# A change to a kernel

A Trainium2 kernel in Tile for eight cores. Each change is traced through the code before it is run; then its result is given, and at the end why.

## The inputs

From the reference program:

~~~python
D_MODEL = 1024
BATCH = 1
SEQ = 512
DEPTH = 2
CTX_LEN = 256
GRID_W = 64
N_MIXERS = 2
N_CONV_LAYERS = (DEPTH + 1) // 2
N_RET_LAYERS = DEPTH // 2
CONV_WIDTH = 31
RET_HEADS = 4
RET_DK = D_MODEL // RET_HEADS
RET_DV = D_MODEL // RET_HEADS
RET_QK = RET_HEADS * RET_DK
RET_V = RET_HEADS * RET_DV
RET_IN = 2 * RET_QK + 3 * RET_V
RET_CHUNK = 128
FFN_DIM = ((8 * D_MODEL // 3 + 127) // 128) * 128
FFN_CONV_WIDTH = 3
ROPE_BASE = 10000.0
NORM_EPS = 1e-6
GN_EPS = 1e-5
kernel_name = "hybrid_conformer_retention_dit"
_drawn_inputs = setup_float32
def setup_float32(seed: int = 0) -> dict:
    key = jax.random.key(0)
    ks = jax.random.split(key, 32)
    f32 = jnp.float32
    d, f = D_MODEL, FFN_DIM
    na, nb = N_CONV_LAYERS, N_RET_LAYERS
    def nrm(k, shape, scale):
        return jax.random.normal(k, shape, f32) * scale
    base_decay = jnp.asarray(np.log(-np.log(1.0 - 2.0 ** (-5.0 - np.arange(RET_HEADS)))), dtype=f32)
    return {
        "x": nrm(ks[0], (BATCH, SEQ, d), 1.0),
        "c": nrm(ks[1], (BATCH, d), 1.0),
        "ctx": nrm(ks[2], (BATCH, CTX_LEN, d), 1.0),
        "c_ctx": nrm(ks[3], (d,), 1.0),
        "ada_w": nrm(ks[4], (DEPTH, d, 6 * d), 0.5 * d ** -0.5),
        "ada_b": nrm(ks[5], (DEPTH, 6 * d), 0.01),
        "norm1_g": 1.0 + nrm(ks[6], (DEPTH, d), 0.02),
        "norm2_g": 1.0 + nrm(ks[7], (DEPTH, d), 0.02),
        "conv_pw1_w": nrm(ks[8], (na, d, 2 * d), d ** -0.5),
        "conv_pw1_b": nrm(ks[9], (na, 2 * d), 0.01),
        "conv_dw_w": nrm(ks[10], (na, CONV_WIDTH, d), CONV_WIDTH ** -0.5),
        "conv_dw_b": nrm(ks[11], (na, d), 0.01),
        "conv_ln_g": 1.0 + nrm(ks[12], (na, d), 0.02),
        "conv_ln_b": nrm(ks[13], (na, d), 0.01),
        "conv_pw2_w": nrm(ks[14], (na, d, d), d ** -0.5),
        "conv_pw2_b": nrm(ks[15], (na, d), 0.01),
        "ret_w_in": nrm(ks[16], (nb, d, RET_IN), d ** -0.5),
        "ret_w_out": nrm(ks[17], (nb, RET_V, d), RET_V ** -0.5),
        "ret_decay_f": base_decay[None, :] + nrm(ks[18], (nb, RET_HEADS), 0.01),
        "ret_decay_b": base_decay[None, :] + nrm(ks[19], (nb, RET_HEADS), 0.01),
        "ret_gn_f": 1.0 + nrm(ks[20], (nb, RET_V), 0.02),
        "ret_gn_b": 1.0 + nrm(ks[21], (nb, RET_V), 0.02),
        "ffn_w_in": nrm(ks[22], (DEPTH, d, 2 * f), d ** -0.5),
        "ffn_dw_w": nrm(ks[23], (DEPTH, FFN_CONV_WIDTH, f), FFN_CONV_WIDTH ** -0.5),
        "ffn_dw_b": nrm(ks[24], (DEPTH, f), 0.01),
        "ffn_w_out": nrm(ks[25], (DEPTH, f, d), f ** -0.5),
        "final_g": 1.0 + nrm(ks[26], (d,), 0.02),
    }
def setup_float32(seed=0):
    import zlib
    import numpy as np
    out = dict(_drawn_inputs(seed))
    spreads = {}
    factors = {'ada_b': 2.978,
     'norm1_g': 5.068,
     'norm2_g': 6.264,
     'conv_pw1_b': 8.0,
     'conv_dw_b': 8.0,
     'conv_ln_g': 8.0,
     'conv_ln_b': 8.0,
     'conv_pw2_b': 8.0,
     'ret_gn_f': 8.0,
     'ret_gn_b': 8.0,
     'ffn_dw_b': 8.0,
     'final_g': 2.792}
    for name, (base, spread) in spreads.items():
        noise = np.random.default_rng([zlib.crc32(name.encode()), seed]).standard_normal(out[name].shape)
        drawn = base * np.exp(spread * noise) if base else spread * noise
        out[name] = __import__('jax').numpy.asarray(drawn.astype(out[name].dtype))
    for name, factor in factors.items():
        out[name] = (out[name] * factor).astype(out[name].dtype)
    return out
def setup_inputs():
    return {k: jnp.asarray(v).astype(jnp.bfloat16) for k, v in setup_float32(0).items()}
~~~

## The kernel

This version passes the check below.

~~~python
import numpy as np
import concourse.bass as bass
from concourse import mybir
from concourse.libnrt import PhysicalAddress, get_dma_mask_from_physical
from concourse.kernels.custom_comms.subchip_allgather import plan
AX = ("core_a", "core_b", "hbm")
BF = mybir.dt.bfloat16
F32 = mybir.dt.float32
ACTF = mybir.ActivationFunctionType
OP = mybir.AluOpType
GROUPS = [list(range(8))]
NX, NC = 64, 32
NE = 448
TABW = NE + 512 + 4 + 4
def input_shard_spec():
    return {
        "x": (None, AX, None),
        "ctx": (None, AX, None),
        "conv_dw_w": (None, None, AX),
        "conv_dw_b": (None, AX),
        "ffn_dw_w": (None, None, AX),
        "ffn_dw_b": (None, AX),
    }
def _tables():
    import ml_dtypes
    bf = ml_dtypes.bfloat16
    ident = np.eye(128, dtype=np.float32)
    perm = np.zeros((128, 128), np.float32)
    for m in range(64):
        perm[m + 64, m] = -1.0
        perm[m, m + 64] = 1.0
    t = np.arange(512)
    pos = [(t // 64).astype(np.float32), (t % 64).astype(np.float32)]
    fr = 10000.0 ** (-np.arange(64, dtype=np.float32) / 64.0)
    fr = np.concatenate([fr, fr])[:, None]
    ib = np.concatenate([ident, perm], axis=1).astype(bf)
    rope = np.zeros((2, 128, 2048), np.float32)
    tab = np.zeros((8, 128, TABW), np.float32)
    j = np.arange(128)
    n = np.arange(NE)
    for s in range(2):
        tq = (64 * np.arange(8)[:, None] + 32 * s + np.arange(32)[None, :]).reshape(-1)
        rope[s, :, 0:512] = np.cos(fr * pos[s])
        rope[s, :, 512:1024] = np.sin(fr * pos[s])
        for d in range(2):
            rope[s, :, 1024 + 256 * d:1280 + 256 * d] = np.cos(fr * pos[d][tq])
            rope[s, :, 1536 + 256 * d:1792 + 256 * d] = np.sin(fr * pos[d][tq])
        for c in range(s, 8, 2):
            tab[c, :, :NE] = (64 * (n // 32 - 6) + 32 * s + n % 32)[None, :] - j[:, None]
            tab[c, :, NE:NE + 256] = tq + 1.0
            tab[c, :, NE + 256:NE + 512] = 512.0 - tq
            for q in range(2):
                tab[c, :, NE + 512 + q] = 255.0 - (j + 128 * q)
                tab[c, :, NE + 514 + q] = j + 128 * q
            tab[c, :, NE + 516 + c // 2] = 1.0
    return ib, rope.astype(bf), tab
def kernel(tc, ins, outs):
    nc = tc.nc
    ib_np, rope_np, tab_np = _tables()
    ib_d = nc.inline_tensor(ib_np, name="ibt")
    rope_d = nc.inline_tensor(rope_np, name="ropet")
    tab_d = nc.inline_tensor(tab_np, name="tabt")
    from contextlib import ExitStack
    with ExitStack() as es:
        cp = es.enter_context(tc.sbuf_pool(name="cst", bufs=1))
        wk = es.enter_context(tc.sbuf_pool(name="wrk", bufs=2))
        pp = es.enter_context(tc.psum_pool(name="psum", bufs=6))
        pq = es.enter_context(tc.psum_pool(name="psumq", bufs=2))
        with tc.manual_schedule(engines={mybir.EngineType.SP, mybir.EngineType.PE, mybir.EngineType.Activation, mybir.EngineType.DVE}):
            _body(tc, nc, ins, outs, cp, wk, pp, pq, ib_d, rope_d, tab_d)
def _body(tc, nc, ins, outs, cp, wk, pp, pq, ib_d, rope_d, tab_d):
    sy, ac, ve, gp, te = nc.sync, nc.scalar, nc.vector, nc.gpsimd, nc.tensor
    SHARE = {"adaB": "g5", "ada1": "g5", "fin1": "g5", "fin0": "g1", "hq": "g1", "adaA": "g2", "rope": "g2",
             "pw2": "g3", "rout": "g3", "rin": "g4", "oall": "g4", "diag": "g6", "pT": "g6",
             "pw1": "g7", "sg": "g7", "xrow": "g8", "orow": "g8", "tab": "g9", "ya": "g9"}
    for _b in range(2):
        for _f in range(3):
            SHARE[f"act1{_b}{_f}"] = f"act0{_b}{_f}"
            SHARE[f"aa1{_b}{_f}"] = f"aa0{_b}{_f}"
    def T(shape, dt, name):
        return cp.tile(list(shape), dt, name=name, tag=SHARE.get(name, name), bufs=1)
    def W(shape, dt, tag, bufs=1):
        return wk.tile(list(shape), dt, name=tag, tag=tag, bufs=bufs)
    def PS(shape, dt=F32):
        return pp.tile(list(shape), dt, name="ps", tag="ps")
    def PQ(shape, dt=F32):
        return pq.tile(list(shape), dt, name="pq", tag="pq")
    def xchg(dst, src, pat, mode="repeat"):
        with tc.collective(replica_groups=GROUPS, shared_outs=[dst], sems=1) as cc:
            (recv,) = cc.sems
            inc = cc.remote_dma_broadcast_einops(dst, src, remote_sem=recv, **{mode: pat})
            cc.wait_inc(recv, inc, acquire=[dst])
    def pair_x(dst, src):
        with tc.collective(replica_groups=GROUPS, shared_outs=[dst], sems=2) as cc:
            passed = cc.remote_sem_update_broadcast(cc.sems[1]).ins
            for arm in tc.SwitchCoreId([mybir.EngineType.Pool], n=128):
                me = arm.pa.phys
                (other,) = [w.dst for w in plan(2, 0)[me].writes if w.dst != me]
                pa = PhysicalAddress.from_phys(other)
                cc.remote_dma(dst, src, remote_sem=cc.sems[0], pid=pa.pnc, routing_id=pa.rid,
                              dma_engine_mask=get_dma_mask_from_physical(me, other))
            cc.wait_inc(cc.sems[0], 16, acquire=[dst])
            cc.wait_inc(cc.sems[1], passed.remote_sem_inc(), acquire=[dst])
    dum = T([1, 2], F32, "dum")
    ve.memset(dum[:], 1.0)
    def table(f):
        ac.activation(dum[:, 1:2], dum[:, 0:1], f)
    t2 = T([128, 128], BF, "t2")
    ve.memset(t2[:], 0.0)
    t2f = T([24, 128], BF, "t2f")
    ve.memset(t2f[:], 0.0)
    crow = T([16, 128], BF, "crow")
    ib = T([128, 256], BF, "ib")
    xrow = T([96, 1024], BF, "xrow")
    t1 = T([128, 128], BF, "t1")
    ac.dma_start(out=crow[0:8, :], in_=ins["c"][0, :].rearrange("(k f) -> k f", f=128))
    ac.dma_start(out=ib[:], in_=ib_d[:, :])
    ac.dma_start(out=crow[8:16, :], in_=ins["c_ctx"][:].rearrange("(k f) -> k f", f=128))
    table(ACTF.Silu)
    ident = ib[:, 0:128]
    perm = ib[:, 128:256]
    pid = sy.partition_id()
    ada = ins["ada_w"]
    adaA = T([128, 8, 256], BF, "adaA")
    adv = ada.rearrange("l (k p) n -> l p k n", p=128)
    def split(dst, src, n):
        K = 8
        for a in range(0, K, K // n):
            sy.dma_start(out=dst[:, a:a + K // n], in_=src[:, a:a + K // n])
    gp.dma_start(out=xrow[0:64, :], in_=ins["x"][0])
    split(adaA, adv[0][:, :, bass.ds(pid * 256, 256)], 2)
    ac.dma_start(out=xrow[64:96, :], in_=ins["ctx"][0])
    gp.dma_start(out=t1[0:96, :], in_=ins["ada_b"].rearrange("l (t f) -> (l t) f", f=128))
    gp.dma_start(out=t1[96:112, :], in_=ins["norm1_g"].rearrange("l (t f) -> (l t) f", f=128))
    gp.dma_start(out=t1[112:128, :], in_=ins["norm2_g"].rearrange("l (t f) -> (l t) f", f=128))
    gp.dma_start(out=t2[35:66, :], in_=ins["conv_dw_w"][0])
    gp.dma_start(out=t2[34:35, :], in_=ins["conv_dw_b"][:, :])
    pw1 = T([128, 8, 2, 128], BF, "pw1")
    pw1v = ins["conv_pw1_w"][0].rearrange("(k p) (g n) -> p k g n", p=128, g=2)
    for a in range(0, 8, 4):
        for g in (1, 0):
            sy.dma_start(out=pw1[:, a:a + 4, g, :], in_=pw1v[:, a:a + 4, g, bass.ds(pid * 128, 128)])
    sy.dma_start(out=t2[32:34, :], in_=ins["conv_pw1_b"][0].rearrange("(g n) -> g n", g=2)[:, bass.ds(pid * 128, 128)])
    sy.dma_start(out=t2[0:8, :], in_=ins["final_g"][:].rearrange("(t f) -> t f", f=128))
    sy.dma_start(out=t2[8:16, :], in_=ins["conv_ln_g"][0].rearrange("(t f) -> t f", f=128))
    sy.dma_start(out=t2[16:24, :], in_=ins["conv_ln_b"][0].rearrange("(t f) -> t f", f=128))
    sy.dma_start(out=t2[24:32, :], in_=ins["conv_pw2_b"][0].rearrange("(t f) -> t f", f=128))
    def load_t2f():
        for ft in range(3):
            w = 128 if ft < 2 else 96
            sy.dma_start(out=t2f[6 * ft:6 * ft + 6, 0:w], in_=ins["ffn_dw_w"].rearrange("l t f -> (l t) f")[:, 128 * ft:128 * ft + w])
            sy.dma_start(out=t2f[18 + 2 * ft:20 + 2 * ft, 0:w], in_=ins["ffn_dw_b"][:, 128 * ft:128 * ft + w])
    gt = T([1, 64], BF, "gt")
    ng = [0]
    def gate(ap):
        sy.dma_start(out=gt[0:1, 2 * ng[0]:2 * ng[0] + 2], in_=ap)
        ng[0] += 1
    pw2v = ins["conv_pw2_w"][0].rearrange("(k p) n -> p k n", p=128)
    def split2(dst, src):
        for a in range(8):
            for h in range(2):
                sy.dma_start(out=dst[:, a, 512 * h:512 * h + 512], in_=src[:, a, 512 * h:512 * h + 512])
    def load_fin(l):
        fin = T([128, 8, 2, 352], BF, f"fin{l}")
        v = ins["ffn_w_in"][l].rearrange("(k p) (g n) -> p k g n", p=128, g=2)
        for a in range(8):
            sy.dma_start(out=fin[:, a, :, :], in_=v[:, a, :, bass.ds(pid * 352, 352)])
        return fin
    def load_wout(l, fts, wo, rows=None):
        v = ins["ffn_w_out"][l].rearrange("(r f) n -> r f n", r=8)
        for ft in fts:
            m = 128 if ft < 2 else 96
            w = cp.tile([128, 8, 1024], BF, name=f"wout{l}_{ft}", tag=("woA", "woB", "g3")[ft], bufs=1)
            wo.append(w)
            load_wrows(l, ft, w, range(8) if rows is None else rows)
        return wo
    def load_wrows(l, ft, w, rows):
        m = 128 if ft < 2 else 96
        v = ins["ffn_w_out"][l].rearrange("(r f) n -> r f n", r=8)
        for r in rows:
            for h0, h1 in ((0, 512), (512, 1024)):
                sy.dma_start(out=w[0:m, r, h0:h1], in_=v[r, 128 * ft:128 * ft + m, h0:h1])
    ones = T([128, 128], BF, "ones")
    ve.memset(ones[:], 1.0 / 1024.0)
    ln16 = T([128, 1], F32, "ln16")
    ve.memset(ln16[:], -float(np.log(16.0)))
    ARS = ACTF.Abs_reciprocal_sqrt
    eps6 = T([128, 1], F32, "eps6")
    ve.memset(eps6[:], 1e-6)
    eps5 = T([128, 1], F32, "eps5")
    ve.memset(eps5[:], 1e-5)
    LT = [512, 256]
    NT = [NX, NC]
    ub = [T([128, LT[b] + 30], BF, f"u{b}") for b in range(2)]
    for b in range(2):
        ve.memset(ub[b][:, 0:15], 0.0)
        ve.memset(ub[b][:, LT[b] + 15:LT[b] + 30], 0.0)
    def bc2(ap, n):
        return ap.unsqueeze(2).to_broadcast([128, ap.shape[1], n])
    def bc1(ap, k):
        return ap.unsqueeze(1).to_broadcast([128, k, ap.shape[1]])
    csil = T([16, 128], BF, "csil")
    ac.activation(csil[:], crow[:], ACTF.Silu)
    table(ARS)
    pt = PQ([128, 128], BF)
    te.transpose(pt[:, 0:16], csil[:], ident[0:16, 0:16])
    cT = T([128, 2, 8], BF, "cT")
    ve.tensor_copy(cT[:], pt[:, 0:16].rearrange("p (a k) -> p a k", a=2))
    xT = [T([128, 8, NX], F32, "xTx"), T([128, 8, NC], F32, "xTc")]
    xp = []
    for half in range(2):
        pt = PS([128, 4, 96], BF)
        xp.append(pt)
        for q in range(4):
            k = 4 * half + q
            te.transpose(pt[:, q, :], xrow[:, 128 * k:128 * k + 128], ident[0:96, 0:96])
        ve.tensor_copy(xT[0][:, 4 * half:4 * half + 4, :], pt[:, :, 0:64])
    def mods_mm(aw, ntile):
        pm = PQ([128, ntile, 2])
        for k in range(8):
            for i in range(ntile):
                te.matmul(pm[:, i, :], aw[:, k, 128 * i:128 * i + 128], cT[:, :, k],
                          start=(i == 0 and k == 0), stop=(i == ntile - 1 and k == 7), skip_group_check=True)
        return pm
    def mods_x(pm, ntile, name):
        mm = T([128, ntile * 2], F32, name + "m")
        ve.tensor_copy(mm[:], pm[:].rearrange("p a b -> p (a b)"))
        ma = T([128, 8, ntile * 2], F32, name)
        xchg(ma[:], mm[:], "R p f -> S p R f")
        return ma
    def sq_half(b, h):
        n = NT[b]
        sq = W([128, 4, n], BF, f"sq{b}", 2)
        ac.activation(sq[:], xT[b][:, 4 * h:4 * h + 4], ACTF.Square)
        return sq
    def rms_mm(b, sqs):
        pm = PQ([128, NT[b]])
        for k in range(8):
            te.matmul(pm[:], ones[:], sqs[k // 4][:, k % 4, :], start=(k == 0), stop=(k == 7))
        return pm
    def rms_rs(b, pm):
        rs = W([128, NT[b]], F32, f"rs{b}")
        ac.activation(rs[:], pm[:], ARS, bias=eps6[:])
        return rs
    pmA = mods_mm(adaA, 2)
    modA = mods_x(pmA, 2, "modA")
    sq0 = [[sq_half(0, h) for h in range(2)]]
    for half in range(2):
        ve.tensor_copy(xT[1][:, 4 * half:4 * half + 4, :], xp[half][:, :, 64:96])
    sq0.append([sq_half(1, h) for h in range(2)])
    pm0 = [rms_mm(b, sq0[b]) for b in range(2)]
    rs0 = [rms_rs(b, pm0[b]) for b in range(2)]
    table(ACTF.Tanh)
    pt = PQ([128, 128], BF)
    te.transpose(pt[:], t1[:], ident)
    P1 = T([128, 128], F32, "P1")
    ve.tensor_copy(P1[:], pt[:])
    adab = [P1[:, 0:48], P1[:, 48:96]]
    n1g = [P1[:, 96:104], P1[:, 104:112]]
    n2g = [P1[:, 112:120], P1[:, 120:128]]
    def norm_mul(b, v):
        n = NT[b]
        t = W([128, 8, n], F32, f"nt{b}")
        for h in range(2):
            q = slice(4 * h, 4 * h + 4)
            ve.tensor_tensor(t[:, q], xT[b][:, q], v(q), OP.mult)
        return t
    def by_rs(b, rs):
        return lambda q: bc1(rs[:], 4)
    def by_A(b, A):
        return lambda q: bc2(A[:, q, b], NT[b])
    def gather(jobs, name):
        tiles = []
        for b, t, v, S, np_ in jobs:
            tiles.append(cp.tile([128, np_, 8 // np_, 8, NT[b]], BF, name=name + f"a{b}", tag=f"hall{b}", bufs=2))
        n_s = sum(jb[4] for jb in jobs)
        gets = []
        with tc.collective(replica_groups=GROUPS, shared_outs=[x[:] for x in tiles], sems=n_s) as cc:
            waits = []
            for (b, t, v, S, np_), ha in zip(jobs, tiles):
                n = NT[b]
                h = T([128, 8, n], BF, f"h{b}")
                w = 8 // np_
                for a in range(np_):
                    for hh_ in range(a * w // 4, (a * w + w) // 4):
                        q = slice(4 * hh_, 4 * hh_ + 4)
                        ve.tensor_tensor(t[:, q], t[:, q], v(q), OP.mult)
                        ve.tensor_tensor(h[:, q], t[:, q], bc2(S[:, q, b], n), OP.add)
                    sem = cc.sems[len(waits)]
                    inc = cc.remote_dma_broadcast_einops(ha[:, a], h[:, a * w:a * w + w], remote_sem=sem, repeat="R p k t -> S p k R t")
                    waits.append((sem, inc, ha[:, a]))
                gets.append(lambda k, ha=ha, w=w: ha[:, k // w, k % w])
            for sem, inc, ap in waits:
                cc.wait_inc(sem, inc, acquire=[ap])
        return gets
    t0 = [norm_mul(b, by_rs(b, rs0[b])) for b in range(2)]
    M0 = T([128, 48, 2], F32, "M0")
    A1 = [T([128, 8, 2], F32, f"A1_{l}") for l in range(2)]
    A2 = [T([128, 8, 2], F32, f"A2_{l}") for l in range(2)]
    ve.tensor_tensor(M0[:, 0:16, :], modA[:].rearrange("p r (i b) -> p (r i) b", b=2), bc2(adab[0][:, 0:16], 2), OP.add)
    ve.scalar_tensor_tensor(A1[0][:], M0[:, 8:16, :], 1.0, bc2(n1g[0], 2), OP.add, OP.mult)
    adaB = T([128, 8, 512], BF, "adaB")
    hA = gather([(b, t0[b], by_A(b, A1[0]), M0[:, 0:8, :], 2 - b) for b in range(2)], "n1_0")
    gate(hA[1](0)[0:1, 0, 0:2])
    split(adaB, adv[0][:, :, bass.ds(pid * 512 + 2048, 512)], 8)
    load_t2f()
    pw2 = T([128, 8, 1024], BF, "pw2")
    split2(pw2, pw2v)
    fin0 = load_fin(0)
    pt = PQ([128, 128], BF)
    te.transpose(pt[:], t2[:], ident)
    P2 = T([128, 128], F32, "P2")
    ve.tensor_copy(P2[:], pt[:])
    fing, lng, lnb, pw2b = P2[:, 0:8], P2[:, 8:16], P2[:, 16:24], P2[:, 24:32]
    pw1ba, pw1bg, dwb, dww = P2[:, 32:33], P2[:, 33:34], P2[:, 34:35], P2[:, 35:66]
    hbg = T([128, 1], F32, "hbg")
    ve.tensor_scalar(hbg[:], pw1bg, 0.5, None, OP.mult)
    diag = T([128, 31, 128], BF, "diag")
    for j in range(31):
        ve.tensor_scalar(diag[:, j, :], ident, dww[:, j:j + 1], None, OP.mult)
    def pw1f(b):
        n = LT[b]
        pg = PS([128, n])
        pa = PS([128, n])
        for hf in range(2):
            for g, p in ((1, pg), (0, pa)):
                for k in range(4 * hf, 4 * hf + 4):
                    te.matmul(p[:], pw1[:, k, g, :], hA[b](k), start=(k == 0), stop=(k == 7), skip_group_check=True)
        th = W([128, n], F32, f"xa{b}")
        ac.activation(th[:], pg[:], ACTF.Tanh, bias=hbg[:], scale=0.5)
        a2 = W([128, n], F32, f"nt{b}")
        ve.tensor_scalar(a2[:], pa[:], pw1ba, 0.5, OP.add, OP.mult)
        ve.scalar_tensor_tensor(ub[b][:, 15:15 + n], th[:], 1.0, a2[:], OP.add, OP.mult)
    pcs = {}
    def dwf(b, j0, j1):
        n = LT[b]
        if j0 == 0:
            pcs[b] = PS([128, n])
        for j in range(j0, j1):
            te.matmul(pcs[b][:], diag[:, j, :], ub[b][:, j:j + n], start=(j == 0), stop=(j == 30))
    def dwx(b):
        n = LT[b]
        u2 = T([128, n], BF, f"u2{b}")
        ve.tensor_scalar(u2[:], pcs[b][:], dwb, None, OP.add)
        uu = T([128, 8, NT[b]], BF, f"ua{b}")
        xchg(uu[:], u2[:], "R p (S t) -> S p R t", "rearrange")
        return uu
    def ln_mm(b, v):
        n = NT[b]
        pm = PQ([128, 2, n])
        sq = W([128, 8, n], BF, f"lsq{b}")
        ac.activation(sq[:], v[:], ACTF.Square)
        for k in range(8):
            te.matmul(pm[:, 0, :], ones[:], v[:, k, :], start=(k == 0), stop=False, skip_group_check=True)
        for k in range(8):
            te.matmul(pm[:, 1, :], ones[:], sq[:, k, :], start=False, stop=(k == 7), skip_group_check=True)
        m2 = W([128, n], F32, f"m2{b}")
        ac.activation(m2[:], pm[:, 0, :], ACTF.Square)
        return pm, m2
    def ln_a(b, v, pm, m2):
        n = NT[b]
        t = W([128, 8, n], F32, f"nt{b}")
        var = W([128, n], F32, f"var{b}")
        ve.tensor_tensor(var[:], pm[:, 1, :], m2[:], OP.subtract)
        ve.tensor_scalar(var[:], var[:], 0.0, None, OP.max)
        rs = W([128, n], F32, f"rs{b}")
        ac.activation(rs[:], var[:], ARS, bias=eps6[:])
        ve.tensor_tensor(t[:], v[:], bc1(pm[:, 0, :], 8), OP.subtract)
        ve.tensor_tensor(t[:], t[:], bc2(lng, n), OP.mult)
        return t, rs
    def ln_b(b, t, rs):
        n = NT[b]
        s = W([128, 8, n], BF, f"sl{b}")
        table(ACTF.Silu)
        for h in range(2):
            q = slice(4 * h, 4 * h + 4)
            ve.tensor_tensor(t[:, q], t[:, q], bc1(rs[:], 4), OP.mult)
            ve.tensor_tensor(t[:, q], t[:, q], bc2(lnb[:, q], n), OP.add)
            ac.activation(s[:, q], t[:, q], ACTF.Silu)
        return s
    def resid(b, po, M, off):
        for d in range(8):
            ve.scalar_tensor_tensor(xT[b][:, d, :], po[d // 4][:, d % 4, :], M[:, off + d, b:b + 1], xT[b][:, d, :], OP.mult, OP.add)
    def proj(b, s, w):
        n = NT[b]
        po = [PS([128, 4, n]) for _ in range(2)]
        for h in range(2):
            for d in range(8):
                for k in range(4 * h, 4 * h + 4):
                    te.matmul(po[d // 4][:, d % 4, :], w[:, k, 128 * d:128 * d + 128], s[:, k, :],
                              start=(h == 0 and d % 4 == 0 and k == 0), stop=(h == 1 and d % 4 == 3 and k == 7), skip_group_check=True)
        return po
    def projc(s, w):
        po = PQ([128, 8, NC])
        for d in range(8):
            for k in range(8):
                te.matmul(po[:, d, :], w[:, k, 128 * d:128 * d + 128], s[:, k, :],
                          start=(d == 0 and k == 0), stop=(d == 7 and k == 7), skip_group_check=True)
        return po
    def residc(po, M, off):
        for d in range(8):
            ve.scalar_tensor_tensor(xT[1][:, d, :], po[:, d, :], M[:, off + d, 1:2], xT[1][:, d, :], OP.mult, OP.add)
    pw1f(0)
    pw1f(1)
    pmB = mods_mm(adaB, 4)
    modB = mods_x(pmB, 4, "modB")
    table(ARS)
    ada1 = T([128, 8, 768], BF, "ada1")
    split(ada1, adv[1][:, :, bass.ds(pid * 768, 768)], 8)
    dwf(0, 0, 31)
    ve.tensor_tensor(M0[:, 16:48, :], modB[:].rearrange("p r (i b) -> p (r i) b", b=2), bc2(adab[0][:, 16:48], 2), OP.add)
    ve.scalar_tensor_tensor(A2[0][:], M0[:, 32:40, :], 1.0, bc2(n2g[0], 2), OP.add, OP.mult)
    for b in range(2):
        gb = W([128, 8], F32, "gb")
        ve.tensor_tensor(gb[:], M0[:, 16:24, b], pw2b, OP.mult)
        ve.tensor_tensor(xT[b][:], xT[b][:], bc2(gb[:], NT[b]), OP.add)
    pt = PQ([128, 128], BF)
    te.transpose(pt[:, 0:24], t2f[:], ident[0:24, 0:24])
    P3 = T([128, 24], F32, "P3")
    ve.tensor_copy(P3[:], pt[:, 0:24])
    ua0 = dwx(0)
    gate(ua0[0:1, 0, 0:2])
    tab = T([128, TABW], F32, "tab")
    for a in range(0, 128, 32):
        sy.dma_start(out=tab[a:a + 32, :], in_=tab_d[bass.ds(pid, 1), a:a + 32, :].rearrange("o p w -> (o p) w"))
    hh = pid // 2
    ss = pid % 2
    dec = T([128, 2, 4], BF, "dec")
    sy.dma_start(out=dec[:, 0, :], in_=ins["ret_decay_f"][0:1, :].partition_broadcast(128))
    sy.dma_start(out=dec[:, 1, :], in_=ins["ret_decay_b"][0:1, :].partition_broadcast(128))
    gnb = T([128, 2, 256], BF, "gnb")
    for r, nm in enumerate(("ret_gn_f", "ret_gn_b")):
        sy.dma_start(out=gnb[:, r, 0:128], in_=ins[nm][0:1, bass.ds(pid * 128, 128)].partition_broadcast(128))
        sy.dma_start(out=gnb[:, r, 128:256], in_=ins[nm][0:1, bass.ds(hh * 256 + 128 - ss * 128, 128)].partition_broadcast(128))
    dwf(1, 0, 17)
    st0 = ln_mm(0, ua0)
    lt0 = ln_a(0, ua0, *st0)
    dwf(1, 17, 31)
    s0 = ln_b(0, *lt0)
    ua1 = dwx(1)
    po = proj(0, s0, pw2)
    table(ARS)
    resid(0, po, M0, 16)
    sqs = [sq_half(0, h) for h in range(2)]
    t = norm_mul(0, by_A(0, A2[0]))
    pm = rms_mm(0, sqs)
    rs = rms_rs(0, pm)
    st1 = ln_mm(1, ua1)
    (hF0,) = gather([(0, t, by_rs(0, rs), M0[:, 24:32, :], 2)], "n2_0")
    lt1 = ln_a(1, ua1, *st1)
    s1 = ln_b(1, *lt1)
    lgs = T([128, 2], F32, "lgs")
    tm = T([128, 2, 4], F32, "tm8")
    ve.tensor_tensor(tm[:], dec[:], bc1(tab[:, NE + 516:NE + 520], 2), OP.mult)
    ve.tensor_reduce(lgs[:], tm[:], mybir.AxisListType.X, OP.add)
    lg = T([128, 2], F32, "lg")
    ac.activation(lg[:], lgs[:], ACTF.Exp)
    ve.tensor_scalar(lg[:], lg[:], -1.0, None, OP.mult)
    msk = T([128, 2, NE], BF, "msk")
    xi = T([128, 2, 256], BF, "xi")
    zet = T([128, 2, 2], F32, "zet")
    for dr in range(2):
        ec = W([128, 512], F32, "ft00", 2)
        ve.tensor_scalar(ec[:, 0:NE], tab[:, 0:NE], 1.0 if dr == 0 else -1.0, 0.0, OP.mult, OP.max)
        ex = W([128, 512], F32, "xa0")
        ac.activation(ex[:, 0:NE], ec[:, 0:NE], ACTF.Exp, scale=lg[:, dr:dr + 1], bias=ln16[:])
        ve.scalar_tensor_tensor(msk[:, dr, :], tab[:, 0:NE], 0.0, ex[:, 0:NE], OP.is_ge if dr == 0 else OP.is_le, OP.mult)
        ac.activation(xi[:, dr, :], tab[:, NE + 256 * dr:NE + 256 * dr + 256], ACTF.Exp, scale=lg[:, dr:dr + 1], bias=ln16[:])
        ac.activation(zet[:, dr, :], tab[:, NE + 512 + 2 * dr:NE + 514 + 2 * dr], ACTF.Exp, scale=lg[:, dr:dr + 1])
    M1 = T([128, 48, 2], F32, "M1")
    def fdw(l, tap, ft):
        return P3[:, 6 * ft + 3 * l + tap:6 * ft + 3 * l + tap + 1]
    def fdb(l, ft):
        return P3[:, 18 + 2 * ft + l:18 + 2 * ft + l + 1]
    def ffn1_ps(b):
        if b == 0:
            return [[PS([128, 512]) for g in range(2)] for ft in range(3)]
        ps = [PS([128, 2, 256]) for ft in range(3)]
        return [[p[:, g, :] for g in range(2)] for p in ps]
    def ffn1_mm(b, ha, fin, P, hf, fts=(0, 1, 2)):
        for ft in fts:
            m = 128 if ft < 2 else 96
            for g in (1, 0):
                for k in range(4 * hf, 4 * hf + 4):
                    te.matmul(P[ft][g][0:m, :], fin[:, k, g, 128 * ft:128 * ft + m], ha(k), start=(k == 0 and (b == 0 or g == 1)), stop=(k == 7 and (b == 0 or g == 0)), skip_group_check=True)
    def ffn1_ev(l, b, P):
        n = LT[b]
        res = []
        for ft in range(3):
            m = 128 if ft < 2 else 96
            pu, pg = P[ft]
            t0 = W([128, n], F32, f"ft0{b}", 2)
            ac.activation(t0[0:m, :], pg[0:m, :], ACTF.Identity, scale=fdw(l, 1, ft)[0:m, :], bias=fdb(l, ft)[0:m, :])
            ve.scalar_tensor_tensor(t0[0:m, 1:n], pg[0:m, 0:n - 1], fdw(l, 0, ft)[0:m, :], t0[0:m, 1:n], OP.mult, OP.add)
            ve.scalar_tensor_tensor(t0[0:m, 0:n - 1], pg[0:m, 1:n], fdw(l, 2, ft)[0:m, :], t0[0:m, 0:n - 1], OP.mult, OP.add)
            sg = W([128, n], BF, f"fsg{b}", 2)
            ac.activation(sg[0:m, :], t0[0:m, :], ACTF.Silu)
            a = T([128, n], BF, f"act{l}{b}{ft}")
            ve.tensor_tensor(a[0:m, :], sg[0:m, :], pu[0:m, :], OP.mult)
            aa = T([128, 8, NT[b]], BF, f"aa{l}{b}{ft}")
            xchg(aa[0:m], a[0:m, :], "R p (S t) -> S p R t", "rearrange")
            res.append(aa)
        return res
    def ffn2_ps(b):
        return [PS([128, 4, NT[b]]) for _ in range(2)]
    def ffn2_mm(aa, wo, po, fts):
        for ft in fts:
            m = 128 if ft < 2 else 96
            for d in range(8):
                for r in range(8):
                    te.matmul(po[d // 4][:, d % 4, :], wo[ft][0:m, r, 128 * d:128 * d + 128], aa[ft][0:m, r, :],
                              start=(ft == 0 and d % 4 == 0 and r == 0), stop=(ft == 2 and d % 4 == 3 and r == 7),
                              skip_group_check=True)
    gate(hF0(7)[0:1, 0, 0:2])
    wout0 = load_wout(0, (0, 1, 2), [])
    rin = T([128, 8, 1024], BF, "rin")
    rv = ins["ret_w_in"][0].rearrange("(k p) n -> p k n", p=128)
    for g in range(2):
        split(rin[:, :, 256 + 128 * g:384 + 128 * g], rv[:, :, bass.ds(pid * 128 + 1024 * (1 + g), 128)], 4)
    for g, o in ((0, 0), (3, 512), (4, 768)):
        split(rin[:, :, o:o + 256], rv[:, :, bass.ds(hh * 256 + 1024 * g, 256)], 4)
    rope = T([128, 2048], BF, "rope")
    for a in range(4):
        sy.dma_start(out=rope[:, 512 * a:512 * a + 512], in_=rope_d[bass.ds(ss, 1), :, 512 * a:512 * a + 512].rearrange("o p w -> (o p) w"))
    P = ffn1_ps(0)
    ffn1_mm(0, hF0, fin0, P, 0)
    po = projc(s1, pw2)
    table(ARS)
    residc(po, M0, 16)
    sqs = [sq_half(1, h) for h in range(2)]
    t = norm_mul(1, by_A(1, A2[0]))
    ffn1_mm(0, hF0, fin0, P, 1, (0,))
    pm = rms_mm(1, sqs)
    rs = rms_rs(1, pm)
    table(ACTF.Silu)
    (hF1,) = gather([(1, t, by_rs(1, rs), M0[:, 24:32, :], 1)], "n2_0")
    ffn1_mm(0, hF0, fin0, P, 1, (1, 2))
    aF0 = ffn1_ev(0, 0, P)
    pmC = mods_mm(ada1, 6)
    modC = mods_x(pmC, 6, "modC")
    P = ffn1_ps(1)
    ffn1_mm(1, hF1, fin0, P, 0)
    ffn1_mm(1, hF1, fin0, P, 1)
    aF1 = ffn1_ev(0, 1, P)
    ve.tensor_tensor(M1[:], modC[:].rearrange("p r (i b) -> p (r i) b", b=2), bc2(adab[1], 2), OP.add)
    ve.scalar_tensor_tensor(A1[1][:], M1[:, 8:16, :], 1.0, bc2(n1g[1], 2), OP.add, OP.mult)
    ve.scalar_tensor_tensor(A2[1][:], M1[:, 32:40, :], 1.0, bc2(n2g[1], 2), OP.add, OP.mult)
    table(ARS)
    po = ffn2_ps(0)
    ffn2_mm(aF0, wout0, po, (0, 1, 2))
    resid(0, po, M0, 40)
    sqs = [sq_half(0, h) for h in range(2)]
    t = norm_mul(0, by_A(0, A1[1]))
    po = ffn2_ps(1)
    ffn2_mm(aF1, wout0, po, (0, 1))
    pm = rms_mm(0, sqs)
    rs = rms_rs(0, pm)
    fin1 = load_fin(1)
    (hx,) = gather([(0, t, by_rs(0, rs), M1[:, 0:8, :], 2)], "n1_1")
    ffn2_mm(aF1, wout0, po, (2,))
    resid(1, po, M0, 40)
    sqs = [sq_half(1, h) for h in range(2)]
    t = norm_mul(1, by_A(1, A1[1]))
    sv = nc.vector.partition_id() % 2
    sa = nc.scalar.partition_id() % 2
    hq = T([128, 8, 256], BF, "hq")
    pk = PS([128, 512])
    pvv = PS([128, 4, 128])
    pq_ = PS([128, 2, 256])
    pg_ = [PS([128, 512]) for _ in range(2)]
    def r_k(hf):
        for k in range(4 * hf, 4 * hf + 4):
            te.matmul(pk[:], rin[:, k, 256:384], hx(k), start=(k == 0), stop=(k == 7), skip_group_check=True)
    def r_v(hf):
        for t in range(4):
            for k in range(4 * hf, 4 * hf + 4):
                te.matmul(pvv[:, t, :], hx(k)[:, 2 * t:2 * t + 2, :].rearrange("p r t -> p (r t)"), rin[:, k, 384:512],
                          start=(t == 0 and k == 0), stop=(t == 3 and k == 7), skip_group_check=True)
    def r_q(hf):
        for d in range(2):
            for k in range(4 * hf, 4 * hf + 4):
                te.matmul(pq_[:, d, :], rin[:, k, 128 * d:128 * d + 128], hq[:, k, :],
                          start=(d == 0 and k == 0), stop=(d == 1 and k == 7), skip_group_check=True)
    def r_g(hf, ts):
        for t in ts:
            for k in range(4 * hf, 4 * hf + 4):
                te.matmul(pg_[t][:], hq[:, k, 128 * t:128 * t + 128], rin[:, k, 512:1024], start=(k == 0), stop=(k == 7), skip_group_check=True)
    def r_hq(a):
        for k in range(4 * a, 4 * a + 4):
            ve.tensor_copy(hq[:, k, :].rearrange("p (r w) -> p r w", r=8), hx(k)[:, :, bass.ds(sv * 32, 32)])
    r_k(0)
    pm = rms_mm(1, sqs)
    rs = rms_rs(1, pm)
    table(ACTF.Silu)
    (hc,) = gather([(1, t, by_rs(1, rs), M1[:, 0:8, :], 1)], "n1_1")
    gate(hx(7)[0:1, 0, 0:2])
    gate(hc(0)[0:1, 0, 0:2])
    rout = T([128, 8, 1024], BF, "rout")
    split2(rout, ins["ret_w_out"][0].rearrange("(k p) n -> p k n", p=128))
    wout1 = load_wout(1, (0,), [])
    r_v(0)
    r_k(1)
    r_hq(0)
    kv = T([128, 2, 1536], BF, "kv")
    kco = W([128, 512], BF, "qcos", 2)
    ksi = W([128, 512], BF, "qsin", 2)
    ve.tensor_tensor(kco[:], pk[:], rope[:, 0:512], OP.mult)
    ve.tensor_tensor(ksi[:], pk[:], rope[:, 512:1024], OP.mult)
    r_hq(1)
    r_v(1)
    ac.activation(kv[:, 0, 512:1024], pvv[:].rearrange("p t v -> p (t v)"), ACTF.Copy)
    pc = PS([128, 2, 256])
    for q in range(2):
        for k in range(8):
            te.matmul(pc[:, q, :], hc(k)[:, 4 * q:4 * q + 4, :].rearrange("p r t -> p (r t)"), rin[:, k, 256:512],
                      start=(q == 0 and k == 0), stop=(q == 1 and k == 7), skip_group_check=True)
    pk2 = PS([128, 512])
    te.matmul(pk2[:], ident, kco[:], start=True, stop=False)
    te.matmul(pk2[:], perm, ksi[:], start=False, stop=True)
    ac.activation(kv[:, 0, 1024:1536], pc[:].rearrange("p q v -> p (q v)"), ACTF.Copy)
    ac.activation(kv[:, 0, 0:512], pk2[:], ACTF.Copy)
    pair_x(kv[:, 1, :], kv[:, 0, :])
    r_q(0)
    r_q(1)
    qco = W([128, 512], BF, "qcos", 2)
    qsi = W([128, 512], BF, "qsin", 2)
    pq2 = pq_[:].rearrange("p d t -> p (d t)")
    ve.tensor_tensor(qco[:], pq2, rope[:, 1024:1536], OP.mult)
    ve.tensor_tensor(qsi[:], pq2, rope[:, 1536:2048], OP.mult)
    r_g(0, (0,))
    r_g(1, (0,))
    pr = PS([128, 2, 256])
    prf = pr[:].rearrange("p d t -> p (d t)")
    te.matmul(prf, ident, qco[:], start=True, stop=False)
    te.matmul(prf, perm, qsi[:], start=False, stop=True)
    qT = T([128, 2, 256], BF, "qT")
    ac.activation(qT[:, 0:1, :], pr[:, bass.ds(sa, 1), :], ACTF.Copy)
    ac.activation(qT[:, 1:2, :], pr[:, bass.ds(1 - sa, 1), :], ACTF.Copy)
    r_g(0, (1,))
    r_g(1, (1,))
    qx = T([128, 2, 2, 256], BF, "qx")
    for dr in range(2):
        ve.tensor_tensor(qx[:, dr], qT[:], bc1(xi[:, dr, :], 2), OP.mult)
    sg = T([128, 2, 2, 256], F32, "sg")
    gsls = []
    for t in range(2):
        gv = pg_[t][:].rearrange("p (r d v) -> p r d v", r=2, d=2)
        gsl = W([128, 512], F32, ("xa0", "ft00")[t], (1, 2)[t])[:].rearrange("p (r d v) -> p r d v", r=2, d=2)
        ac.activation(gsl[:, :, 0:1, :], gv[:, :, bass.ds(sa, 1), :], ACTF.Silu)
        ac.activation(gsl[:, :, 1:2, :], gv[:, :, bass.ds(1 - sa, 1), :], ACTF.Silu)
        gsls.append(gsl)
    def mk_sg(t):
        ve.tensor_tensor(sg[:, t], gsls[t].rearrange("p r i v -> p r (i v)"), gnb[:], OP.mult)
    mk_sg(0)
    pT = T([128, 2, 4, 256], BF, "pT")
    for t in range(0, 4, 2):
        p = PS([128, 2, 256])
        for i in range(2):
            for j in range(2):
                te.matmul(p[:, j, :], kv[:, i, 128 * (t + j):128 * (t + j) + 128], qT[:, i, :],
                          start=(j == 0 and i == 0), stop=(j == 1 and i == 1), skip_group_check=True)
        for j in range(2):
            w0 = (6 - 2 * (t + j)) * 32
            ve.tensor_tensor(pT[:, :, t + j, :], bc1(p[:, j, :], 2), msk[:, :, w0:w0 + 256], OP.mult)
    mk_sg(1)
    kz = T([128, 2, 2, 2, 128], BF, "kz")
    for dr in range(2):
        for q in range(2):
            ve.tensor_scalar(kz[:, dr, q], kv[:, :, 1024 + 256 * q:1152 + 256 * q], zet[:, dr, q:q + 1], None, OP.mult)
    yS = T([128, 2, 256], BF, "yS")
    ps_o = [PS([128, 2, 256]) for _ in range(2)]
    def o_j(t):
        for j in range(4):
            for dr in range(2):
                te.matmul(ps_o[t][:, dr, :], pT[:, dr, j, 128 * t:128 * t + 128], kv[:, :, 512 + 128 * j:640 + 128 * j],
                          start=(dr == 0 and j == 0), stop=False, skip_group_check=True)
    def o_c(t):
        for dr in range(2):
            for i in range(2):
                te.matmul(ps_o[t][:, dr, :], qx[:, dr, i, 128 * t:128 * t + 128], st[:, dr, i, :],
                          start=False, stop=(dr == 1 and i == 1), skip_group_check=True)
    o_j(0)
    st = T([128, 2, 2, 256], BF, "st")
    for dr in range(2):
        p = PS([128, 2, 256])
        for i in range(2):
            for q in range(2):
                te.matmul(p[:, i, :], kz[:, dr, q, i, :], kv[:, :, 1152 + 256 * q:1280 + 256 * q],
                          start=(i == 0 and q == 0), stop=(i == 1 and q == 1), skip_group_check=True)
        ac.activation(st[:, dr], p[:], ACTF.Copy)
    table(ARS)
    o_j(1)
    o_c(0)
    o_c(1)
    mvs = []
    for t in range(2):
        mv = W([128, 2, 2], F32, "mv", 2)
        bs = [W([128, 6], F32, "bs", 4) for _ in range(2)]
        for dr in range(2):
            ve.bn_stats(bs[dr][:], ps_o[t][:, dr, :])
        for dr in range(2):
            ve.bn_aggr(mv[:, dr, :], bs[dr][:])
        rsg = W([128, 2], F32, "rsg", 2)
        ac.activation(rsg[:], mv[:, :, 1], ARS, bias=eps5[:])
        for dr in range(2):
            ac.activation(sg[:, t, dr], sg[:, t, dr], ACTF.Copy, scale=rsg[:, dr:dr + 1])
        mvs.append(mv)
    for t in range(2):
        y = W([128, 2, 256], BF, "yb16", 2)
        for dr in range(2):
            ve.scalar_tensor_tensor(y[:, dr], ps_o[t][:, dr, :], mvs[t][:, dr, 0:1], sg[:, t, dr], OP.subtract, OP.mult)
        pt = PQ([128, 2, 128])
        for i in range(2):
            for dr in range(2):
                te.matmul(pt[:, i, :], y[:, dr, 128 * i:128 * i + 128], ident, start=(i == 0 and dr == 0),
                          stop=(i == 1 and dr == 1), skip_group_check=True)
        ac.activation(yS[:, :, 128 * t:128 * t + 128], pt[:], ACTF.Copy)
    ya = T([128, 8, 2, 32], BF, "ya")
    xchg(ya[:], yS[:], "R p i (S t) -> S p R i t", "rearrange")
    gate(ya[0:1, 0, 0, 0:2])
    wout1 = load_wout(1, (1,), wout1, range(4))
    yT = T([128, 4, 2, 2, 32], BF, "yT")
    yav = ya[:].rearrange("p (h s) i t -> p h s i t", s=2)
    ve.tensor_copy(yT[:, :, :, 0, :], yav[:, :, 0])
    ac.activation(yT[:, :, 0, 1, :], yav[:, :, 1, 1], ACTF.Copy)
    ve.tensor_copy(yT[:, :, 1, 1, :], yav[:, :, 1, 0])
    po = proj(0, yT[:].rearrange("p h d s t -> p (h d) (s t)"), rout)
    resid(0, po, M1, 16)
    table(ARS)
    sqs = [sq_half(0, h) for h in range(2)]
    t = norm_mul(0, by_A(0, A2[1]))
    pm = rms_mm(0, sqs)
    rs = rms_rs(0, pm)
    table(ACTF.Silu)
    (hL,) = gather([(0, t, by_rs(0, rs), M1[:, 24:32, :], 2)], "n2_1")
    gate(hL(7)[0:1, 0, 0:2])
    load_wrows(1, 1, wout1[1], range(4, 8))
    wout1 = load_wout(1, (2,), wout1)
    P = ffn1_ps(0)
    ffn1_mm(0, hL, fin1, P, 0)
    ffn1_mm(0, hL, fin1, P, 1)
    aL = ffn1_ev(1, 0, P)
    table(ARS)
    po = ffn2_ps(0)
    ffn2_mm(aL, wout1, po, (0, 1, 2))
    resid(0, po, M1, 40)
    sqs = [sq_half(0, h) for h in range(2)]
    xg = W([128, 8, 64], F32, "xa0")
    ve.tensor_tensor(xg[:], xT[0][:], bc2(fing, 64), OP.mult)
    pm = rms_mm(0, sqs)
    rs = rms_rs(0, pm)
    yb = T([128, 8, 64], BF, "yb")
    orow = T([64, 1024], BF, "orow")
    oall = T([64, 2, 8, 512], BF, "oall")
    ov = outs[0][0].rearrange("(r p) f -> p r f", p=64)
    with tc.collective(replica_groups=GROUPS, shared_outs=[oall[:]], sems=2) as cc:
        inc = []
        for half in range(2):
            q = slice(4 * half, 4 * half + 4)
            f = slice(512 * half, 512 * half + 512)
            ve.tensor_tensor(yb[:, q], xg[:, q], bc1(rs[:], 4), OP.mult)
            pt = PQ([64, 4, 128], BF)
            for i in range(4):
                te.transpose(pt[:, i, :], yb[:, 4 * half + i, :], ident)
            ac.activation(orow[:, f], pt[:].rearrange("p q f -> p (q f)"), ACTF.Copy)
            inc.append(cc.remote_dma_broadcast_einops(oall[:, half], orow[:, f], remote_sem=cc.sems[half], repeat="R p f -> S p R f"))
        for half in range(2):
            cc.wait_inc(cc.sems[half], inc[half], acquire=[oall[:, half]])
    for half in range(2):
        f = slice(512 * half, 512 * half + 512)
        (sy if half == 0 else ac).dma_start(out=ov[:, :, f], in_=oall[:, half])
~~~

## The check

Each version is built for the chip and then run in the instruction-level simulator with its race detector on. The run must end, and the outputs must be finite and agree with the reference within bounds. A version can fail by a data race, a semaphore race, a deadlock, NaN or inf, wrong values, a read of memory that it has not written, or a refusal by the build. The simulator fills memory that was never written with NaN and refuses most reads of bytes that still belong to an earlier tile. Tile gives a tile its slot at its first write; tiles of one tag take their slots in the order in which the code first writes them, while other ready work may be reordered; a deadlock over slots is found when the kernel is built.

## Change 1, to the kernel above

~~~diff
--- before.py
+++ after.py
@@ -365,18 +365,23 @@
         ve.tensor_scalar(var[:], var[:], 0.0, None, OP.max)
         rs = W([128, n], F32, f"rs{b}")
         ac.activation(rs[:], var[:], ARS, bias=eps6[:])
-        ve.tensor_tensor(t[:], v[:], bc1(pm[:, 0, :], 8), OP.subtract)
-        ve.tensor_tensor(t[:], t[:], bc2(lng, n), OP.mult)
+        for h in range(2):
+            q = slice(4 * h, 4 * h + 4)
+            ve.tensor_tensor(t[:, q], v[:, q], bc1(pm[:, 0, :], 4), OP.subtract)
         return t, rs
     def ln_b(b, t, rs):
         n = NT[b]
         s = W([128, 8, n], BF, f"sl{b}")
         table(ACTF.Silu)
-        for h in range(2):
-            q = slice(4 * h, 4 * h + 4)
-            ve.tensor_tensor(t[:, q], t[:, q], bc1(rs[:], 4), OP.mult)
-            ve.tensor_tensor(t[:, q], t[:, q], bc2(lnb[:, q], n), OP.add)
-            ac.activation(s[:, q], t[:, q], ACTF.Silu)
+        q = slice(0, 4)
+        ve.tensor_tensor(t[:, q], t[:, q], bc1(rs[:], 4), OP.mult)
+        ve.tensor_tensor(t[:, q], t[:, q], bc2(lng[:, q], n), OP.mult)
+        ve.tensor_tensor(t[:, q], t[:, q], bc2(lnb[:, q], n), OP.add)
+        q = slice(4, 8)
+        ve.tensor_tensor(t[:, q], t[:, q], bc1(rs[:], 4), OP.mult)
+        ac.activation(s[:, 0:4], t[:, 0:4], ACTF.Silu)
+        for k in range(4, 8):
+            ac.activation(s[:, k], t[:, k], ACTF.Silu, scale=lng[:, k:k + 1], bias=lnb[:, k:k + 1])
         return s
     def resid(b, po, M, off):
         for d in range(8):
@@ -384,12 +389,61 @@
     def proj(b, s, w):
         n = NT[b]
         po = [PS([128, 4, n]) for _ in range(2)]
-        for h in range(2):
-            for d in range(8):
-                for k in range(4 * h, 4 * h + 4):
-                    te.matmul(po[d // 4][:, d % 4, :], w[:, k, 128 * d:128 * d + 128], s[:, k, :],
-                              start=(h == 0 and d % 4 == 0 and k == 0), stop=(h == 1 and d % 4 == 3 and k == 7), skip_group_check=True)
+        for g in range(2):
+            for h in range(2):
+                for d in range(4 * g, 4 * g + 4):
+                    for k in range(4 * h, 4 * h + 4):
+                        te.matmul(po[g][:, d % 4, :], w[:, k, 128 * d:128 * d + 128], s[:, k, :],
+                                  start=(h == 0 and d % 4 == 0 and k == 0), stop=(h == 1 and d % 4 == 3 and k == 7), skip_group_check=True)
         return po
+    def pre_ffn(l, M):
+        xA = W([128, 8, 64], F32, "nt0")
+        ve.tensor_tensor(xA[:], xT[0][:], bc2(A2[l][:, :, 0], 64), OP.mult)
+        MA = W([128, 8], F32, "MA")
+        ve.tensor_tensor(MA[:], M[:, 16:24, 0], A2[l][:, :, 0], OP.mult)
+        Sb = W([128, 8], BF, "Sb")
+        ve.tensor_copy(Sb[:], M[:, 24:32, 0])
+        wsum = W([128, 3], F32, "wsum")
+        ve.tensor_reduce(wsum[:], P3[:, 0:18].rearrange("p (f l t) -> p f l t", l=2, t=3)[:, :, l, :], mybir.AxisListType.X, OP.add)
+        return xA, MA, Sb, wsum
+    def ws_mm(fin, Sb):
+        pw = PQ([128, 6])
+        for ft in range(3):
+            m = 128 if ft < 2 else 96
+            for g in range(2):
+                i = 2 * ft + g
+                for k in range(8):
+                    te.matmul(pw[0:m, i:i + 1], fin[:, k, g, 128 * ft:128 * ft + m], Sb[:, k:k + 1],
+                              start=(i == 0 and k == 0), stop=(i == 5 and k == 7), skip_group_check=True)
+        return pw
+    def gather_x(l, po, M, pre, fin, name):
+        xA, MA, Sb, wsum = pre
+        ha = cp.tile([128, 2, 4, 8, 64], BF, name=name + "a0", tag="hall0", bufs=2)
+        ra = W([128, 8, 64], F32, "ra")
+        with tc.collective(replica_groups=GROUPS, shared_outs=[ha[:], ra[:]], sems=3) as cc:
+            h = T([128, 8, 64], BF, "h0")
+            inc = []
+            for a in range(2):
+                for d in range(4 * a, 4 * a + 4):
+                    ve.scalar_tensor_tensor(h[:, d], po[a][:, d % 4, :], MA[:, d:d + 1], xA[:, d], OP.mult, OP.add)
+                inc.append(cc.remote_dma_broadcast_einops(ha[:, a], h[:, 4 * a:4 * a + 4], remote_sem=cc.sems[a], repeat="R p k t -> S p k R t"))
+            resid(0, po, M, 16)
+            sqs = [sq_half(0, h_) for h_ in range(2)]
+            pw = ws_mm(fin, Sb)
+            pm = rms_mm(0, sqs)
+            rs = rms_rs(0, pm)
+            inc.append(cc.remote_dma_broadcast_einops(ra[:], rs[:], remote_sem=cc.sems[2], repeat="R p t -> S p R t"))
+            for a in range(2):
+                cc.wait_inc(cc.sems[a], inc[a], acquire=[ha[:, a]])
+            cc.wait_inc(cc.sems[2], inc[2], acquire=[ra[:]])
+        wsb = W([128, 6], F32, "wsb")
+        ve.memset(wsb[:], 0.0)
+        ve.tensor_copy(wsb[:, 0:4], pw[:, 0:4])
+        ve.tensor_copy(wsb[0:96, 4:6], pw[0:96, 4:6])
+        cb = W([128, 3], F32, "cb")
+        ve.tensor_tensor(cb[:], wsum[:], wsb[:, 1:6:2], OP.mult)
+        ve.tensor_tensor(cb[:], cb[:], P3[:, 18 + l:24:2], OP.add)
+        return (lambda k: ha[:, k // 4, k % 4]), (ra, wsb, cb)
     def projc(s, w):
         po = PQ([128, 8, NC])
         for d in range(8):
@@ -402,12 +456,13 @@
             ve.scalar_tensor_tensor(xT[1][:, d, :], po[:, d, :], M[:, off + d, 1:2], xT[1][:, d, :], OP.mult, OP.add)
     pw1f(0)
     pw1f(1)
-    pmB = mods_mm(adaB, 4)
-    modB = mods_x(pmB, 4, "modB")
     table(ARS)
     ada1 = T([128, 8, 768], BF, "ada1")
     split(ada1, adv[1][:, :, bass.ds(pid * 768, 768)], 8)
-    dwf(0, 0, 31)
+    dwf(0, 0, 12)
+    pmB = mods_mm(adaB, 4)
+    modB = mods_x(pmB, 4, "modB")
+    dwf(0, 12, 31)
     ve.tensor_tensor(M0[:, 16:48, :], modB[:].rearrange("p r (i b) -> p (r i) b", b=2), bc2(adab[0][:, 16:48], 2), OP.add)
     ve.scalar_tensor_tensor(A2[0][:], M0[:, 32:40, :], 1.0, bc2(n2g[0], 2), OP.add, OP.mult)
     for b in range(2):
@@ -438,15 +493,11 @@
     dwf(1, 17, 31)
     s0 = ln_b(0, *lt0)
     ua1 = dwx(1)
+    pre = pre_ffn(0, M0)
     po = proj(0, s0, pw2)
     table(ARS)
-    resid(0, po, M0, 16)
-    sqs = [sq_half(0, h) for h in range(2)]
-    t = norm_mul(0, by_A(0, A2[0]))
-    pm = rms_mm(0, sqs)
-    rs = rms_rs(0, pm)
+    hF0, fx0 = gather_x(0, po, M0, pre, fin0, "n2_0")
     st1 = ln_mm(1, ua1)
-    (hF0,) = gather([(0, t, by_rs(0, rs), M0[:, 24:32, :], 2)], "n2_0")
     lt1 = ln_a(1, ua1, *st1)
     s1 = ln_b(1, *lt1)
     lgs = T([128, 2], F32, "lgs")
@@ -501,6 +552,30 @@
             xchg(aa[0:m], a[0:m, :], "R p (S t) -> S p R t", "rearrange")
             res.append(aa)
         return res
+    def ffn1_evx(l, P, fx):
+        ra, wsb, cb = fx
+        raf = ra[:].rearrange("p r t -> p (r t)")
+        res = []
+        for ft in range(3):
+            m = 128 if ft < 2 else 96
+            pu, pg = P[ft]
+            gp_ = W([128, 514], F32, "gpad")
+            ve.tensor_scalar(gp_[0:m, 0:514:513], wsb[0:m, 2 * ft + 1:2 * ft + 2].to_broadcast([m, 2]), -1.0, None, OP.mult)
+            ve.tensor_tensor(gp_[0:m, 1:513], pg[0:m, :], raf[0:m, :], OP.mult)
+            t0 = W([128, 512], F32, "ft00", 2)
+            ac.activation(t0[0:m, :], gp_[0:m, 1:513], ACTF.Identity, scale=fdw(l, 1, ft)[0:m, :], bias=cb[0:m, ft:ft + 1])
+            ve.scalar_tensor_tensor(t0[0:m, :], gp_[0:m, 0:512], fdw(l, 0, ft)[0:m, :], t0[0:m, :], OP.mult, OP.add)
+            ve.scalar_tensor_tensor(t0[0:m, :], gp_[0:m, 2:514], fdw(l, 2, ft)[0:m, :], t0[0:m, :], OP.mult, OP.add)
+            sg = W([128, 512], BF, "fsg0", 2)
+            ac.activation(sg[0:m, :], t0[0:m, :], ACTF.Silu)
+            uu = W([128, 512], F32, "xa0")
+            ve.tensor_tensor(uu[0:m, :], pu[0:m, :], raf[0:m, :], OP.mult)
+            a = T([128, 512], BF, f"act{l}0{ft}")
+            ve.scalar_tensor_tensor(a[0:m, :], uu[0:m, :], wsb[0:m, 2 * ft:2 * ft + 1], sg[0:m, :], OP.add, OP.mult)
+            aa = T([128, 8, 64], BF, f"aa{l}0{ft}")
+            xchg(aa[0:m], a[0:m, :], "R p (S t) -> S p R t", "rearrange")
+            res.append(aa)
+        return res
     def ffn2_ps(b):
         return [PS([128, 4, NT[b]]) for _ in range(2)]
     def ffn2_mm(aa, wo, po, fts):
@@ -535,7 +610,7 @@
     table(ACTF.Silu)
     (hF1,) = gather([(1, t, by_rs(1, rs), M0[:, 24:32, :], 1)], "n2_0")
     ffn1_mm(0, hF0, fin0, P, 1, (1, 2))
-    aF0 = ffn1_ev(0, 0, P)
+    aF0 = ffn1_evx(0, P, fx0)
     pmC = mods_mm(ada1, 6)
     modC = mods_x(pmC, 6, "modC")
     P = ffn1_ps(1)
@@ -724,22 +799,18 @@
     ve.tensor_copy(yT[:, :, :, 0, :], yav[:, :, 0])
     ac.activation(yT[:, :, 0, 1, :], yav[:, :, 1, 1], ACTF.Copy)
     ve.tensor_copy(yT[:, :, 1, 1, :], yav[:, :, 1, 0])
+    pre = pre_ffn(1, M1)
     po = proj(0, yT[:].rearrange("p h d s t -> p (h d) (s t)"), rout)
-    resid(0, po, M1, 16)
     table(ARS)
-    sqs = [sq_half(0, h) for h in range(2)]
-    t = norm_mul(0, by_A(0, A2[1]))
-    pm = rms_mm(0, sqs)
-    rs = rms_rs(0, pm)
+    hL, fxL = gather_x(1, po, M1, pre, fin1, "n2_1")
     table(ACTF.Silu)
-    (hL,) = gather([(0, t, by_rs(0, rs), M1[:, 24:32, :], 2)], "n2_1")
     gate(hL(7)[0:1, 0, 0:2])
     load_wrows(1, 1, wout1[1], range(4, 8))
     wout1 = load_wout(1, (2,), wout1)
     P = ffn1_ps(0)
     ffn1_mm(0, hL, fin1, P, 0)
     ffn1_mm(0, hL, fin1, P, 1)
-    aL = ffn1_ev(1, 0, P)
+    aL = ffn1_evx(1, P, fxL)
     table(ARS)
     po = ffn2_ps(0)
     ffn2_mm(aL, wout1, po, (0, 1, 2))
~~~

### Trace

1. Hunks in order.
   - `ln_a`: the subtract is done in halves, and the `lng` multiply goes.
   - `ln_b`: half 0 gets rs, `lng`, `lnb` on Vector. Half 1 gets rs only, then four Silu with `scale=lng[:, k:k+1], bias=lnb[:, k:k+1]`.
   - `proj`: bank loop `g` outermost.
   - New `pre_ffn` (tags nt0, MA, Sb, wsum), `ws_mm` (one PQ bank), `gather_x` (hall0, h0, new ra, wsb, cb; 3 semaphores).
   - `mods_mm(adaB)`/`mods_x` move behind the ada1 load, between dwf(0,0,12) and dwf(0,12,31).
   - Layer 0's norm2 is replaced by `gather_x`; `ln_mm(1)` comes after it.
   - New `ffn1_evx` (new gpad; ft00, fsg0, xa0), used at both b=0 FFN calls; layer 1 gets the same replacement.

2. LN algebra. Half 0 is ((v-mean)*rs)*lng+lnb. In half 1, Silu's input is scale*in+bias with in=(v-mean)*rs, the same value. `lng` and `lnb` are F32 slices of P2, each [128,1], legal pointer operands. Does s have a gap? `s[:, 0:4]` plus k=4..7 covers all 8. Closed.

3. `proj`. For g=0, the first matmul (h=0,d=0,k=0) has start and clears that bank's bits. d=1..3 then find clear bits and overwrite; later k and h=1 accumulate. Stop falls on d=3,k=7. For g=1, d=4 has d%4==0, so start clears po[1]'s own bank. The two tiles are separate PSUM tiles, so no group clears another. Vector may read po[0] while po[1] is being filled: different banks.

4. Slot g5. `ada1 = T(...)` shares g5 with adaB at one slot, and `split(ada1, ...)` now precedes `mods_mm(adaB, 4)` in the code. Does this cycle? SP blocks on ada1's first write until adaB's readers finish. Those are PE matmuls behind pw1f and dwf(0,0,12), which need hA, pw1, diag and u0. pw1 is loaded earlier on SP, and adaB's own split is also earlier. Nothing PE needs before `mods_mm(adaB)` sits behind ada1 on SP. SP stalls, PE runs on, adaB is released and ada1 is written. The same shape stands in `load_wout(0, (0,1,2), [])`, whose g3 tile is written ahead of `projc(s1, pw2)`; it resolves for the same reason.

5. modB's consumers: `M0[:, 16:48, :]` is still computed after dwf(0,12,31) in code, after modB. pcs[0] is made at j0==0; start is j=0 and stop is j=30. The pmB group is in another bank, so interleaving it with the open dwf group disturbs no bits.

6. `pre_ffn` sources. xA = xT*A2 is taken after the `gb` addition to xT. For l=0, A2[0], M0 and P3 are all written before ln_mm(0); for l=1, A2[1] and M1 were made after aF1. The nt0 slot: lt0's t is last read by the ln_b Silus, which wait on nothing later. `wsum` reduces P3 viewed as (f l t): index 6ft+3l+tap, which matches `fdw`.

7. `gather_x` value. h = po*M16*A2 + xT*A2 = x_new*A2, the old product without rs and S. The rs is sent separately: `rms_mm` uses an all-1/1024 matrix, so every partition of rs holds the same 64 values. "R p t -> S p R t" puts core R's 64 values in ra[:, R, :], so `raf` column 64R+t matches `ha`'s [8,64] order.

8. `ws_mm`: i=2ft+g runs 0..5. The first matmul, i=0,k=0, m=128, clears the bank; each later column overwrites at k=0 and accumulates after. For ft=2, m=96, so rows 96..127 of columns 4,5 are never written. Are they read? `wsb` is memset, then copied from `pw[:, 0:4]` and `pw[0:96, 4:6]`. Not read. Rows 96..127 of P3 for ft=2 are zero from t2f's memset, so cb is finite everywhere.

9. Convolution. With c = wsb[:, 2ft+1], the wanted gate input is rs*g+c with zero outside. Interior: sum of taps*rs*g + c*wsum + b. `cb` supplies c*wsum+b from columns 1,3,5 and P3 18+l, 20+l, 22+l, as `fdb` does. At the edge, `gp_[0:m, 0:514:513]` selects elements 0 and 513 (two, matching `to_broadcast([m, 2])`) and holds -c, cancelling that tap's c. Column i reads gp_ i, i+1, i+2, the tokens i-1, i, i+1. The u side is (pu*ra + wsb[2ft])*sg. Values agree with the old formula; rounding of h and S to bf16 is of the old order.

10. PQ has 2 slots. Order: P3's pt, st0's pm, pw, rms pm, st1's pm. pw lives until the wsb copies. If st1's pm takes pw's slot, PE waits on those Vector copies, which need only pw and earlier Vector work. They precede ln_a(1) on Vector. No cycle. Layer 1 has no ln_mm following; its `ffn1_ps` uses the other pool.

11. fin0 is read earlier on PE. It is loaded before ada1 on SP, so that load does not wait for PE's later work. fin1 is loaded well before layer 1's `ws_mm`.

12. Semaphores and reuse. Three sends use sems[0..2], each waited on with its own inc and acquiring its own region. The ra slot is named in `shared_outs`; its second use follows layer 0's evx readers. How the collective signals readiness is not printed, but h and ha use the same mechanism. rs0's next write must wait for its send, a tracked reader.

13. Space, per partition, each tile rounded to 32 B. g1..g9: 11264+4096+16384+16384+12288+7936+4096+2048+3872 = 78368; woA/woB 32768; hall 24576; act/aa 9216; kv, qT, qx, kz, yS, st, yT, yb 16384. The other constants: dum..t1 without xrow 1568 (six tiles), gt..eps 480, u 1664, csil..xT 3360, mods 896, P1/M0/A 1152, h 1536, P2/hbg 544, u2/ua 3072, P3..M1 4480. The cst sum is 180064. wrk before: 27552. Total 207616.
    New: ra 2048, gpad 2080, five small tiles 160, or 4288. Total 211904 against 208*1024 = 212992, the usable size the Trainium skill's SBUF page gives as approximate. 1088 B remain: fits, narrowly.

14. New operands. Stepped slices 1:6:2, 18+l:24:2 and 0:514:513 are ordinary free-dim steps. Every new Vector op has at most one PSUM tensor input, and all its inputs start at partition 0, so no quadrant mismatch arises. gpad at one buffer makes ft+1's writes wait for ft's reads on Vector and Scalar, both earlier in their queues.

15. Weighing. No certain fault was found. The riskiest new accesses are the g5 order, closed by PE's independence from SP after ada1, and pw's unwritten rows, closed by `ve.tensor_copy(wsb[0:96, 4:6], pw[0:96, 4:6])`. The residual risk is the 1088 B margin, which would surface at build. The forecast is a pass.

Verdict before the run: it passes the check (chance of passing: 82 in 100).

### Result

The version passed the check.

## Why change 1 passed

A near version read memory that it had not written, or went out of bounds:

~~~text
concourse.bass_interp.WorkerFailure: Worker process crashed during simulation: 1 (exit code 1), 2 (exit code 1), 3 (exit code 1), 4 (exit code 1), 5 (exit code 1), 6 (exit code 1), 7 (exit code 1), 8 (exit code 1)
Worker 1 raised RuntimeError: Attempt to read data for psum tensor pq_697 (id: 20) accessed memory that's potentially conflicting with
- pq_491 (line 87, id: 15)
(The other workers' errors are in this exception's `raised`, and on stderr.)
~~~

From that version to this one:

~~~diff
--- before.py
+++ after.py
@@ -438,5 +438,7 @@
             cc.wait_inc(cc.sems[2], inc[2], acquire=[ra[:]])
         wsb = W([128, 6], F32, "wsb")
-        ve.tensor_copy(wsb[:], pw[:])
+        ve.memset(wsb[:], 0.0)
+        ve.tensor_copy(wsb[:, 0:4], pw[:, 0:4])
+        ve.tensor_copy(wsb[0:96, 4:6], pw[0:96, 4:6])
         cb = W([128, 3], F32, "cb")
         ve.tensor_tensor(cb[:], wsum[:], wsb[:, 1:6:2], OP.mult)
~~~

The near version failed at the two PSUM columns filled for the third feature tile. `ws_mm` uses `m = 128 if ft < 2 else 96`, so for ft=2 it writes `pw[0:96, 4:6]`. Partitions 96 to 127 of columns 4 and 5 receive no write from this tile.

The near version evacuated with `ve.tensor_copy(wsb[:], pw[:])`, which reads all 128 partitions of all six columns. Its message says that a read of psum tensor `pq_697` touched memory potentially conflicting with `pq_491`, an earlier tile from the same `PQ` helper. The repair changes nothing but this evacuation, and the version with it passed, so the 32 unwritten rows of columns 4 and 5 are those bytes. The message does not say which `ws_mm` call it was.

The deciding rule comes from the check: most reads of bytes still belonging to an earlier tile are refused, as the near version's copy was. This version reads `pw[:, 0:4]` and `pw[0:96, 4:6]` only, and `ve.memset(wsb[:], 0.0)` supplies the rows that `cb` later multiplies over all partitions.

Values hold too: `cb` plus the `-c` edge pads of `gp_` reproduce the zero-padded convolution. On a chip (not run), the near version's stale rows would probably not reach the output, since later reads stop at `[0:m]`.

The trace in hindsight. Step 8 decided it: it named the unwritten rows 96 to 127 of columns 4 and 5 and the narrowed copy that avoids them. The near run confirms that exposure.

Recounted: 180064 + 27552 = 207616 bytes, plus 4288 gives 211904, leaving 1088 below 212992.

The pass settles the doubts of step 4 (g5 order), step 10 (`pw` slot) and step 13 (space) for the checker. Step 12 rested in part on the unprinted ready signal of the collective; `wait_inc` makes later accesses of the buffers in `acquire=` wait, but it executes nothing and holds up no engine by itself.

To carry over. When a change fills one PSUM tile by matmuls of unequal row counts, compare the rows and columns each matmul writes with those the evacuating copy reads, and check that any SBUF rows left uncopied are initialised before a full-height read.
